# A change to a kernel

A Trainium2 kernel in raw Bass. Each change is traced through the code before it is run; then its result is given, and at the end why.

## The inputs

From the reference program:

~~~python
D_MODEL = 1024
BATCH = 1
SEQ = 256
DEPTH = 4
N_MIXERS = 3
HEAD_DIM = 64
N_HEADS = 12
MIX_WIDTH = N_HEADS * HEAD_DIM
N_MEM = 256
N_MEM_HEADS = 4
MEM_WIDTH = N_MEM_HEADS * HEAD_DIM
ROPE_DIM = HEAD_DIM // 4
ROPE_THETA = 500000.0
POS_OFFSET_RANGE = 8192
IDX_HEADS = 8
IDX_DIM = 64
TOPK_MAX = 256
QBLOCK_A = 64
DIL_PAIRS = ((128, 1), (512, 4), (2048, 16))
B_GROUP_HEADS = 4
B_V_DIM = MIX_WIDTH // B_GROUP_HEADS
MOBA_BLOCK = 256
MOBA_TOPK = 3
QBLOCK_C = 16
D_FF = -(-8 * D_MODEL // (3 * 256)) * 256
ALPHA = (2 * DEPTH) ** 0.25
BETA = (8 * DEPTH) ** -0.25
LN_EPS = 1e-5
WIDTH_A = 3 * MIX_WIDTH + IDX_HEADS * IDX_DIM + IDX_HEADS + IDX_DIM + MEM_WIDTH
WIDTH_BC = 3 * MIX_WIDTH + MEM_WIDTH
DEPTH_2 = 2
PLE_DIM = 256
DA_HEADS = 4
DA_V = 2 * HEAD_DIM
DA_QK = DA_HEADS * 2 * HEAD_DIM
DA_WIDTH = DA_HEADS * DA_V
MLA_HEADS = 8
MLA_NOPE = 64
MLA_ROPE = 32
MLA_V = 64
MLA_Q_RANK = 256
MLA_KV_RANK = 128
MLA_WIDTH = MLA_HEADS * MLA_V
SW_HEADS = 8
SW_KV_HEADS = 2
def setup_inputs(seed=0):
    out = dict(first_inputs(seed))
    for name, value in second_inputs(seed + 1).items():
        if name != "x":
            out[name + "_2"] = value
    return out
def setup_inputs(seed=0):
    import zlib
    import numpy as np
    out = dict(_drawn_inputs(seed))
    spreads = {}
    factors = {'mem_ln_g': 8.0,
     'idx_kn_g': 5.959,
     'idx_kn_b': 6.708,
     'mla_q_norm_2': 5.75,
     'mla_kv_norm_2': 2.772,
     'sw_sinks_2': 5.228}
    for name, (base, spread) in spreads.items():
        noise = np.random.default_rng([zlib.crc32(name.encode()), seed]).standard_normal(out[name].shape)
        drawn = base * np.exp(spread * noise) if base else spread * noise
        out[name] = __import__('jax').numpy.asarray(drawn.astype(out[name].dtype))
    for name, factor in factors.items():
        out[name] = (out[name] * factor).astype(out[name].dtype)
    return out
~~~

## The kernel

This version passes the check below. Parts that the changes do not touch are left out, as marked.

~~~python
import math
from contextlib import ExitStack
import numpy as np
import concourse.bass as bass
from concourse import mybir
F32 = mybir.dt.float32
F32R = mybir.dt.float32r
I32 = mybir.dt.int32
ALU = mybir.AluOpType
ACT = mybir.ActivationFunctionType
AX = mybir.AxisListType
P = 128
T = 2
N = T * P
D = 1024
DEPTH = 4
HD = 64
MIX = 768
HEADS = MIX // HD
MEMW = 256
IDXH = 8
TOPK = min(256, N // 4)
FF = 2816
# ... lines 24 to 27 left out
DA_H, MLA_H, SW_H = 4, 8, 8
MLA_K = 96
BIAS_HEADS = DA_H + SW_H
REL_BUCKETS = 32
NEG = -1e30
SENTINEL = -3e38
SCALE = HD ** -0.5
MLA_SCALE = MLA_K ** -0.5
CAUSAL = 384
FULL = 512
REL_ROW = 384
CHUNK = 512
UK = 2
RAW = 10
# ... lines 42 to 48 stand in the diff
TWO_PI_1 = 6.28125
# ... lines 50 to 55 left out
    rel = 255 - np.arange(REL_ROW)
    n = np.maximum(rel, 0)
    nf = np.maximum(n, 1).astype(np.float32)
    half = REL_BUCKETS // 2
# ... lines 60 to 93 left out
    def __init__(self, eng, kind, it, cost, sem, after, prio, lat, room, inc):
        self.eng = eng
        self.kind = kind
        self.it = it
        self.cost = cost
        self.sem = sem
        self.after = [k for k in after if k is not None]
        self.prio = prio
        self.lat = lat
        self.room = room
        self.inc = inc
        self.seq = 0
        self.n = 0
        self.begin = None
        self.end = None
        self.left = 0
        self.at = 0.0
        self.then = []
        self.release = None
        self.slot = None
        self.held = []
class Batch:
    def __init__(self, moves, dst, split, fed, clear):
        self.moves = moves
        self.dst = dst
        self.split = split
        self.fed = fed
        self.clear = clear
        self.turn = None
        self.hi = None
        self.take = None
class Chunk:
    def __init__(self, acts, k_tiles, col, width, how, dst, eng, clear):
        self.acts = acts
        self.k_tiles = k_tiles
        self.col = col
        self.width = width
        self.how = how
        self.dst = dst
        self.eng = eng
        self.clear = clear
        self.units = []
        self.take = [None, None]
        self.gate = [None, None]
class Unit:
    def __init__(self, u, k0, nk, row, chunk, weight):
        self.u = u
        self.k0 = k0
        self.nk = nk
        self.row = row
        self.chunk = chunk
        self.weight = weight
        self.load = None
        self.split = None
        self.low = None
        self.mm = [None, None]
        self.fed = [None, None]
class Step:
    def __init__(self, q, k, v, out, width=CAUSAL, dv=HD, scale=SCALE, flavour="plain", mask=None,
                 heads_out=None, bias_row=0, block=1, layer=0, mask_at=None, z=None, z_fed=(), banks=None):
        self.q = q
        self.k = k
        self.v = v
        self.out = out
        self.width = width
        self.dv = dv
        self.scale = scale
        self.flavour = flavour
        self.mask = mask
        self.heads_out = heads_out
        self.bias_row = bias_row
        self.block = block
        self.layer = layer
        self.mask_at = mask_at
        self.z = z
        self.z_fed = z_fed
        self.banks = banks
        self.maps = len(q)
        self.turns = 1 if flavour == "dilated" else len(q)
# ... lines 173 to 178 stand in the diff
        self.logits = None
        self.top = None
        self.probs = None
        self.combine = None
        self.normal = [None, None]
        self.turn = [None, None]
        self.take = [None, None]
        self.values = None
        self.out_hi = None
        self.scaled = None
        self.outputs = None
# ... lines 190 to 199 stand in the diff
        self.add = None
class Gain:
    def __init__(self, j, g, b):
        self.j = j
        self.g = g
        self.b = b
        self.load = None
        self.need = 0
        self.rest = None
class Stage:
    def __init__(self, fn, fed, t=None, layer=None, src=None, dst=None, low=None, z=None, gain=None, half=None,
                 banks=None, keep=False):
        self.fn = fn
        self.fed = fed
        self.t = t
        self.layer = layer
        self.src = src
        self.dst = dst
        self.low = low
        self.z = z
        self.gain = gain
        self.half = half
        self.banks = banks
        self.keep = keep
def pe_cost(width):
    return width / 2.4 + 14
class Plan:
    def __init__(self):
        self.tasks = []
        self.units = []
# ... lines 230 to 236 stand in the diff
    def task(self, eng, kind, it, cost, sem, after=(), prio=1, lat=0, room=None, inc=1):
        k = Task(eng, kind, it, cost, sem, after, prio, lat, room, inc)
        k.seq = len(self.tasks)
        self.tasks.append(k)
        return k
    def arrange(self):
# ... lines 243 to 270 left out
        while left:
# ... lines 272 to 295 left out
            if k.sem is not None:
                count[k.sem] = count.get(k.sem, 0) + k.inc
# ... lines 298 to 300 left out
            for f in k.then:
                f.at = max(f.at, k.end + k.lat + (CROSS if f.eng != k.eng else 0))
                f.left -= 1
# ... lines 304 to 315 stand in the diff
    def split_batch(self, moves, dst, fed, clear=()):
        b = Batch(moves, dst, True, fed, [c for c in clear if c is not None])
        b.turn = self.task("PE", "turn_in", b, 110 * len(moves), "t_ready", [*fed, *b.clear], prio=0,
                           room=("tps", [(0,), (1,)]))
        b.hi = self.task("ACT", "batch_hi", b, 590, "t_hi", [b.turn, *b.clear], prio=0)
        b.take = self.task("DVE", "take", b, 690, "t_taken", [b.hi], prio=0)
        b.turn.release = b.take
        return b
    def tile_batches(self, source, k0, nk, dst, d0, t, fed, clear=()):
        out = []
        for k in range(0, nk, 4):
            m = min(4, nk - k)
            b = self.split_batch([(source, t, (k0 + k + j) * P, P) for j in range(m)], (dst, d0 + k, m, P, t), fed, clear)
            for j in range(m):
                self.fed[dst][t][d0 + k + j] = b.take
            out.append(b)
        return out
    def head_batches(self, source, cols, width, dst, d0, fed, clear=()):
        out = []
        for i in range(0, len(cols), 2):
            pair = cols[i:i + 2]
            moves = [(source, t, c, width) for c in pair for t in range(T)]
            b = Batch(moves, (dst, d0 + i, len(pair), width, None), False, fed, [c for c in clear if c is not None])
            b.turn = self.task("PE", "turn_in", b, 110 * len(moves), "t_ready", [*fed, *b.clear], prio=0,
                               room=("tps", [(0,), (1,)]))
            b.take = self.task("DVE", "take", b, 690, "t_taken", [b.turn, *b.clear], prio=0)
            b.turn.release = b.take
            out.append(b)
        return out
    def open_chunk(self, weight, k_tiles, acts, spec, fed=((), ()), clear=((), ()), banks=None, hold=((), ()),
                   rows=None, gains=None):
        col, width, how, dst = spec
        eng = "ACT" if how in ("silu", "sigmoid") else "DVE"
        ch = Chunk(acts, k_tiles, col, width, how, dst, eng, [[c for c in clear[t] if c is not None] for t in range(T)])
        banks = banks or BANKS
        base = 2 if acts == "s2" else 0
# ... lines 352 to 392 left out
    def attention(self, steps, qk, score_banks, clear=()):
        for i, s in enumerate(steps):
# ... lines 395 to 398 left out
            s.qk = qk[i] if isinstance(qk, dict) else qk
# ... lines 400 to 406 stand in the diff
                after += [*b2.turn[:b2.turns], b2.combine]
# ... lines 408 to 444 left out
    def stage(self, cost, fn, fed, prio=1, **kw):
        return self.task("DVE", "stage", Stage(fn, fed, **kw), cost, "stage", fed, prio=prio)
def plan(w):
    p = Plan()
    def lin(weight, k_tiles, acts, specs, **kw):
# ... lines 450 to 456 stand in the diff
            st = dict(t=t, gain=gain, banks=banks, keep=keep)
            first = p.task("DVE", "stage", Stage(fn + "_scale", fed[t], **st), scale, None, fed[t], prio=0)
            halves = []
            for half in range(2):
                one = p.stage(apply, fn, [gain.load, first, *also[t]], prio=0, half=half, **st)
                halves.append(one)
# ... lines 463 to 498 stand in the diff
        qm = 2888 if kind == 0 else 2304
# ... lines 500 to 512 stand in the diff
            last = lin(win, 8, "x", [(2816, 328, "index_keys", (src, 2816))], clear=[u_clear] * T)[0]
            ri = []
            for t in range(T):
                bank = last.units[0].mm[t]
# ... lines 517 to 534 stand in the diff
                                 room=("ops", [(0,), (1,)]))
                gr.relu = p.task("ACT", "index_relu", gr, 600, "index_relu", [gr.turn], prio=0)
                gr.add = p.task("DVE", "index_add", gr, 450 * len(gr.heads), "index_added",
                                [gr.relu, groups[i - 1].add if i else None, *takes([last])], prio=0)
# ... lines 539 to 548 stand in the diff
            vq += copy([v_a], banks=[[(3,)], [(3,)]] if kind == 1 else [[(0,)], [(1,)]])
            qm_taken = takes(vq[:1])
            clear_qk = [p.steps[-1].scores]
        x_used = p.used["x"][1]
        qk = []
        for i in range(0, 6, 2):
            for dst, col in (("QT", P * i), ("KT", MIX + P * i)):
# ... lines 556 to 562 stand in the diff
        if kind == 1:
            steps = []
# ... lines 565 to 577 left out
        steps = [pair(6 + i, i, "MKV", MEMW + P * i, width=FULL, banks=[(2, 3), (0, 1)]) for i in range(2)] + steps
        for s in steps:
            if s.width != FULL:
                s.fed = takes(vq)
# ... lines 582 to 591 stand in the diff
                      rows=MIXED)
# ... lines 593 to 597 left out
        silu = up = None
        turned = [None, None]
        for i, (c, n) in enumerate(widths):
            silu = lin(w["w_gate_up"][l], 8, "x", [(c, n, "silu", ("G",))],
                       clear=[[up.take[t]] if up else [last_values] for t in range(T)])[0]
            up = lin(w["w_gate_up"][l], 8, "x", [(FF + c, n, "up", i)], fed=[[silu.take[t]] for t in range(T)],
                     clear=[[turned[t]] for t in range(T)])[0]
            for t in range(T):
                turned[t] = p.tile_batches("H", 0, n // P, "h", c // P, t, [up.take[t]])[-1].turn
        g = p.gain("ln2_g", "ln2_b", l)
        down = lin(w["w_down"][l], FF // P, "h", [(c, n, "residual", c) for c, n in column_chunks(0, D)])
        u_clear = [down[-1].units[-1].mm[1]]
        fed = [[ch.take[t] for ch in down] for t in range(T)]
# ... lines 611 to 615 left out
    da, low, qm, keys, vm = ("U", 2048, 0), ("U", 928, 4096), ("U", 768, 0), ("U", 768, 1536), ("U", 512, 3072)
    sw, sw_z, sw_k = ("U", 768, 5952), ("U", 512, 1536), ("U", 256, 2560)
    ple_rows, ple_out = ("U", 256, 3072), ("U", D, 0)
    for l in range(DEPTH_2):
# ... lines 620 to 630 left out
        def copy(src, at, cols, how="copy", clear=(), **kw):
            return lin(win, 8, "x", [(c, n, how, (src, at + c - cols[0][0])) for c, n in cols],
                       clear=[[*u_clear, *clear]] * T, **kw)
# ... lines 634 to 652 left out
        steps = [Step(q=[(i, HD * m, HD) for m in range(2)], k=[(i, HD * m, HD) for m in range(2)],
                      v=[(da, 1024 + P * i)] * 2, out=P * i, dv=P, flavour="differential", mask="bias",
                      heads_out=da, bias_row=i, block=2, layer=l, mask_at=bias, z=(da, 1536), z_fed=gained)
                 for i in range(4)]
        for s in steps:
            s.fed = takes(qkv[2:3])
        p.attention(steps, [b.take for b in q + k], [(2, 3)])
        bq = lin(win, 8, "x", [(C_BQ, 416, "latent", None)], banks=fill)[0]
        latent = []
        for t in range(T):
# ... lines 663 to 669 stand in the diff
        a_turned, branch_a = branch(w["w_br_a_2"], da, gates, True, [steps[-1].outputs])
        used = p.used["s"]
        for t in range(T):
            p.tile_batches(low, 0, 2, "s", 0, t, [latent[t]], used)
# ... lines 674 to 680 stand in the diff
        swc = copy(sw, 0, [(C_CQ, 512)])
# ... lines 682 to 685 left out
        steps = [Step(q=[(2 * i + m, 0, MLA_K) for m in range(2)], k=[(2 * i + m, 0, MLA_K) for m in range(2)],
                      v=[(vm, HD * (2 * i + m)) for m in range(2)], out=P * i, scale=MLA_SCALE,
                      mask="causal", heads_out=qm, block=2, layer=l, mask_at=bias, z=(low, 416), z_fed=takes(bz))
                 for i in range(4)]
        for s in steps:
            s.fed = takes(kvb)
        p.attention(steps, [b.take for b in q + k], [(2, 3)])
# ... lines 693 to 697 left out
        _, branch_b = branch(w["w_br_b_2"], qm, gates, False, [steps[-1].outputs])
# ... lines 699 to 703 left out
        steps = [Step(q=[(i, HD * m, HD) for m in range(2)], k=[(i // 2, HD * m, HD) for m in range(2)],
                      v=[(sw, 640 + HD * (i // 2)) for m in range(2)], out=P * i, flavour="sinks",
                      mask="bias", heads_out=sw, bias_row=2 * i, block=2, layer=l, mask_at=bias, z=(sw_z, 0),
                      z_fed=takes(cz)) for i in range(4)]
        for s in steps:
            s.fed = takes(swc)
        p.attention(steps, [b.take for b in q + k], [(2, 3)])
        gates = gate(2, branch_b, banks=fill)
        ple = p.task("ACT", "load_ple", (l, mla_gone), 500, "ple_landed", [mla_gone], lat=4000, inc=16)
        _, branch_c = branch(w["w_br_c_2"], sw, gates, False, [steps[-1].outputs])
# ... lines 714 to 716 left out
        used = p.used["s"]
# ... lines 718 to 735 left out
        u_clear = [ready[0][-1], ready[1][-1]]
# ... lines 737 to 740 left out
def build(nc, a, out):
    p = plan(a)
    order = p.order
    rel_rows = nc.dram_tensor("rel_rows", [BIAS_HEADS, P, REL_ROW], F32, kind="Internal").ap()
    mem_kv = nc.dram_tensor("mem_kv", [DEPTH, P, T * 512], F32, kind="Internal").ap()
    with ExitStack() as ctx:
        def sb(name, shape, dt=F32):
            return ctx.enter_context(nc.sbuf_tensor(name, shape, dt))
        def sem(name):
            return ctx.enter_context(nc.semaphore(name))
# ... lines 751 to 756 left out
        ctx.enter_context(nc.sbuf_tensor("raw_or_lo", [P, RAW, UK, CHUNK], F32))
        w_hi = sb("w_hi", [P, SPLIT, UK, CHUNK], F32R)
        xT_hi = sb("xT_hi", [P, 8, N], F32R)
        xT_lo = sb("xT_lo", [P, 8, N], F32R)
        x = sb("x_rows", [P, T, D])
        tmp = sb("tmp", [P, T * D])
        gain = sb("gain", [P, 2, 2, D])
# ... lines 764 to 768 left out
        sinks = sb("sinks", [P, 2, SW_H])
        neg_sinks = sb("neg_sinks", [P, 2, SW_H])
        neg_lam = sb("neg_lam", [P, 2])
        trig = sb("trig", [P, 2, T, 24])
        stats = sb("stats", [P, T, 2, 6])
        small = sb("small", [P, 10, 16])
# ... lines 775 to 780 left out
        with att:
# ... lines 782 to 787 stand in the diff
            PT = sba("PT", [P, 2, 512])
        ffn = ExitStack()
        with ffn:
            hT_hi = ffn.enter_context(nc.sbuf_tensor("hT_hi", [P, FF // P, N], F32R))
            hT_lo = ffn.enter_context(nc.sbuf_tensor("hT_lo", [P, FF // P, N], F32R))
            G = ffn.enter_context(nc.sbuf_tensor("G", [P, T, CHUNK], F32))
            H = ffn.enter_context(nc.sbuf_tensor("H", [P, T, CHUNK], F32))
        ctx.enter_context(nc.sbuf_tensor("attention_or_ffn", [P, 7488 + 4096 + 6 * CAUSAL + 1024], F32))
        first = ExitStack()
        with first:
            masks = first.enter_context(nc.sbuf_tensor("masks", [P, 4, CAUSAL], F32))
            selected = first.enter_context(nc.sbuf_tensor("selected", [P, CAUSAL], F32))
            scores = first.enter_context(nc.sbuf_tensor("scores", [P, CAUSAL], F32))
            MKV = first.enter_context(nc.sbuf_tensor("MKV", [P, T * 512], F32))
            KI = first.enter_context(nc.sbuf_tensor("KI", [P, T * P], F32))
# ... lines 803 to 806 left out
        ctx.enter_context(nc.sbuf_tensor("first_or_second", [P, 4 * CAUSAL + 2 * CAUSAL + T * 512 + T * P], F32))
        sT_hi = ctx.enter_context(nc.sbuf_tensor("sT_hi", [P, 4, N], F32R))
        sT_lo = ctx.enter_context(nc.sbuf_tensor("sT_lo", [P, 4, N], F32R))
        acc = ctx.enter_context(nc.psum_tensor("acc", [P, 4, 512], F32))
# ... lines 811 to 817 stand in the diff
            "scores_ready", "logits_ready", "max_ready", "probs_ready", "combined", "pv_ready",
# ... lines 819 to 823 left out
        def rows(src):
            if src == "x":
                return x[:]
            if src == "tmp":
                return tmp[:].rearrange("p (t c) -> p t c", t=T)
            if src == "H":
                return H[:]
            if src == "Y":
                return gain[:, :, 1, :]
            if src == "KI":
                return KI[:].rearrange("p (t c) -> p t c", t=T)
            if src == "MKV":
                return MKV[:].rearrange("p (t c) -> p t c", t=T)
            name, cols, off = src
# ... lines 838 to 850 stand in the diff
                return buf[0:width, d0:d0 + m, :].rearrange("p k n -> p (k n)")
            return buf[0:width, d0:d0 + m, P * t:P * t + P]
# ... lines 853 to 861 left out
        def tile_cols(s, t):
            if s.width == FULL:
                return slice(256 * t, 256 * t + 256)
# ... lines 865 to 887 stand in the diff
                slot = g.j % 2
                if g.j >= 2:
                    for done in p.gains[g.j - 2].rest:
                        sp.wait_ge(S["stage"], done.n)
                name, row = g.g
                src = a[name] if row is None else a[name][row]
                sp.dma_start(gain[:, slot, 0, :], src.partition_broadcast(P)).then_inc(gain_landed[slot], 16)
                if g.b[0]:
                    name, row = g.b
                    src = a[name] if row is None else a[name][row]
                    sp.dma_start(gain[:, slot, 1, :], src.partition_broadcast(P)).then_inc(gain_landed[slot], 16)
            def load_unit(u):
                if u.u >= RAW:
                    sp.wait_ge(S["mm_done"], p.units[u.u - RAW].mm[1].n)
# ... lines 902 to 905 left out
            for k in order["SP"]:
# ... lines 907 to 910 left out
                elif k.kind == "mem":
# ... lines 912 to 918 stand in the diff
                        sp.wait_ge(S["stage"], d.n)
                    sp.dma_start(out[0, P * t:P * t + P, :], x[:, t, :]).then_inc(S["out_landed"], 16)
            sp.wait_ge(S["out_landed"], 16 * T)
# ... lines 922 to 944 left out
        def _(act):
# ... lines 946 to 1009 left out
                    hi, _ = act_tile("mixed", tile)
# ... lines 1011 to 1013 left out
            for k in order["ACT"]:
# ... lines 1015 to 1026 left out
                elif k.kind == "normalise":
# ... lines 1028 to 1043 stand in the diff
                                  .to_broadcast([BIAS_HEADS, P, REL_ROW])).then_inc(S["rel_rows_saved"], 16)
                elif k.kind == "save_mem_kv":
# ... lines 1046 to 1058 stand in the diff
                    for s in over:
                        act.wait_ge(S["logits_ready"], s.logits.n)
                        act.wait_ge(S["pv_ready"], s.values.n)
                    if at_first:
                        act.wait_ge(S["rel_rows_saved"], 16)
                        act.dma_start(causal_2[:], a["c_masks"][:, 0, :]).then_inc(S["bias_landed"], 16)
                    for off, lo, n in ((255, 0, P), (127, P, N)):
                        src = bass.AP(rel_rows.tensor, off + P * REL_ROW * head,
                                      [[REL_ROW - 1, P], [P * REL_ROW, heads], [1, n]])
                        act.dma_start(bias[:, 0:heads, lo:lo + n], src).then_inc(S["bias_landed"], 16)
# ... lines 1069 to 1074 left out
        def _(pe):
# ... lines 1076 to 1085 left out
            def index_scores(k):
                gr = k.it
                pe.wait_ge(S["t_taken"], max(b.take.n for b in gr.qk))
                for h in k.held:
                    pe.wait_ge(S[h.sem], h.n)
                w = P * (gr.t + 1)
# ... lines 1092 to 1099 stand in the diff
                ch = u.chunk
# ... lines 1101 to 1194 left out
        def _(dve):
            v = nc.vector
            chain = [0]
            def link(ins):
                chain[0] += 1
                ins.then_inc(S["dve_chain"], 1)
                dve.wait_ge(S["dve_chain"], chain[0])
# ... lines 1202 to 1281 left out
                return ins
# ... lines 1283 to 1294 stand in the diff
                    v.tensor_scalar(ang[:, t, 0:8], L[:, 512:520], L[:, 540 + t:541 + t], None, ALU.mult)
# ... lines 1296 to 1299 left out
                for i, quarter in enumerate((0.0, 0.25)):
# ... lines 1301 to 1305 left out
                    link(v.scalar_tensor_tensor(out=rr, in0=n_turn, scalar=-TWO_PI_2, in1=rr, op0=ALU.mult, op1=ALU.add))
# ... lines 1307 to 1314 stand in the diff
                                L[0:BIAS_HEADS, 1536:1536 + REL_ROW], ALU.add).then_inc(S["rel_rows_made"], 1)
            def table_lambda():
                dve.wait_ge(S["lambda_exp"], 1)
                for l in range(DEPTH_2):
                    lam_init = 0.8 - 0.6 * math.exp(-0.3 * l)
# ... lines 1320 to 1326 stand in the diff
                dve.wait_ge(gain_landed[slot], g.need)
                return gain[:, slot, 0, :], gain[:, slot, 1, :]
            def take_batch(b):
# ... lines 1330 to 1334 left out
                else:
# ... lines 1336 to 1342 stand in the diff
                dve.wait_ge(S["mm_done"], ch.units[-1].mm[t].n)
                for c in ch.clear[t]:
                    dve.wait_ge(S[c.sem], c.n)
                if ch.how == "copy":
# ... lines 1347 to 1353 stand in the diff
                    to = rows(src)[:, t, col:col + ch.width].rearrange("p (n d) -> p n d", d=size)
                    rest = slice(2 * half, size) if at == 0 else slice(0, at)
# ... lines 1356 to 1368 left out
                elif ch.how == "index_keys":
# ... lines 1370 to 1372 left out
                    v.bn_stats(stats[:, t, 0, :], ps[:, IDXH:IDXH + HD])
# ... lines 1374 to 1380 stand in the diff
                                                op0=ALU.mult, op1=ALU.add))
# ... lines 1382 to 1384 left out
                elif ch.how == "up":
                    dve.wait_ge(S["acc_taken_act"], ch.gate[t].n)
                    ins = v.tensor_tensor(H[:, t, 0:ch.width], G[:, t, 0:ch.width], ps, ALU.mult)
                elif ch.how in ("branch_first", "branch"):
                    dve.wait_ge(S["acc_taken_act"], ch.gate[t].n)
# ... lines 1390 to 1466 left out
                    v.scalar_tensor_tensor(out=rows("tmp")[:, t, HALF[st.half]], in0=in_bank(st), scalar=rs[:, own(t)],
                                           in1=halves(st.gain, st.half)[0], op0=ALU.mult, op1=ALU.mult
                                           ).then_inc(done, 1)
# ... lines 1470 to 1618 left out
                        hi, lo = act_tile("mixed", tile)
# ... lines 1620 to 1642 left out
            for k in order["DVE"]:
# ... lines 1644 to 1661 left out
                elif k.kind == "index_add":
# ... lines 1663 to 1668 stand in the diff
                    table_lambda()
# ... lines 1670 to 1683 left out
~~~

## The check

Each version is built for the chip and then run in the instruction-level simulator with its race detector on. The run must end, and the outputs must be finite and agree with the reference within bounds. A version can fail by a data race, a semaphore race, a deadlock, NaN or inf, wrong values, a read of memory that it has not written, or a refusal by the build. The simulator fills memory that was never written with NaN and refuses most reads of bytes that still belong to an earlier tile. The race detector takes semaphore waits and drains, with what follows from them, as order. Queue order serves between TensorE's matmuls and transposes, except in the row-tile case below; on another engine it does not order a compute instruction's write after an earlier compute instruction's read, whatever the distance. It also counts as data races, when nothing orders them, two engines on one PSUM bank and 32-partition quadrant, reads included; two matmuls from different row tiles of one tiling mode into one bank and quadrant; and two Pool instructions in which different Q7 cores both read or both write the same 16 partitions, the cores being counted from each operand's start partition. A wait on an engine's compute instruction covers its earlier compute instructions. Most reads of SBUF or PSUM bytes last written under another tensor's name are refused, padding included.

## Change 1, to the kernel above

~~~diff
--- before.py
+++ after.py
@@ -42,7 +42,9 @@
 SPLIT = 8
 LAG = 5
 CROSS = 120
-PROLOGUE = 14
+FIRST_CONSTANTS = 3
+CONSTANTS = 11
+STAGED = 6288
 BANKS = [[(0,), (2,)], [(1,), (3,)]]
 MIXED = {0: 6, 2: 0, 4: 2, 6: 4}
 ANY = [[(0,), (2,), (1,), (3,)], [(1,), (3,), (0,), (2,)]]
@@ -173,6 +175,7 @@
         self.s = 0
         self.i = 0
         self.qk = []
+        self.apart = []
         self.fed = []
         self.clear = []
         self.scores = None
@@ -190,10 +193,12 @@
         self.before = None
         self.before2 = None
 class IndexGroup:
-    def __init__(self, t, heads, src):
+    def __init__(self, t, heads, src, queries, keys):
         self.t = t
         self.heads = heads
         self.src = src
+        self.queries = queries
+        self.keys = keys
         self.qk = []
         self.turn = None
         self.relu = None
@@ -230,7 +235,7 @@
         self.gains = []
         self.steps = []
         self.fed = {"x": [[None] * 8 for _ in range(T)], "h": [[None] * (FF // P) for _ in range(T)],
-                    "s": [[None] * 4 for _ in range(T)], "mixed": [[None] * 8 for _ in range(T)]}
+                    "s": [[None] * 4 for _ in range(T)], "mixed": [[None] * 8 for _ in range(T)], "m": [[None] * 8 for _ in range(T)]}
         self.used = {"x": [None, None], "s": [None, None]}
         self.order = {}
         self.gain_slot = [0, 0]
@@ -304,12 +309,12 @@
                 if not f.left:
                     ready[f.eng].append(f)
             left -= 1
-    def gain(self, name_g, name_b, row):
+    def gain(self, name_g, name_b, row, behind=None):
         g = Gain(len(self.gains), (name_g, row), (name_b, row))
         slot = g.j % 2
         self.gain_slot[slot] += 32 if name_b else 16
         g.need = self.gain_slot[slot]
-        free = self.gains[g.j - 2].rest if g.j >= 2 else []
+        free = [*(self.gains[g.j - 2].rest if g.j >= 2 else []), behind]
         g.load = self.task("SP", "gain", g, 1000 * (2 if name_b else 1), None, after=free, lat=6000)
         self.gains.append(g)
         return g
@@ -400,7 +405,7 @@
             b1, b2 = s.before, s.before2
             wide = s.width * s.maps
             s.scores = self.task("PE", "scores", s, 450 * s.maps, "scores_ready",
-                                 [*s.qk, b1.scores if i else None], prio=0,
+                                 [*s.qk, *s.apart, b1.scores if i else None], prio=0,
                                  room=("acc", s.banks or score_banks))
             after = [s.scores, s.mask_at]
             if b2 is not None:
@@ -450,7 +455,7 @@
         return [p.open_chunk(weight, k_tiles, acts, spec, **kw) for spec in specs]
     def takes(chunks):
         return [ch.take[t] for ch in chunks for t in range(T)]
-    def norm_tiles(fn, gain, fed, source, chunks=None, keep=False, also=((), ()), scale=2400, apply=1600):
+    def norm_tiles(fn, gain, fed, source, chunks=None, keep=False, also=((), ()), scale=2400, apply=1600, acts="x"):
         done = []
         for t in range(T):
             banks = [ch.units[0].mm[t] for ch in chunks] if chunks else None
@@ -463,36 +468,43 @@
                 if chunks and not keep:
                     banks[half].release = one
                 if source is not None:
-                    p.tile_batches(source, 4 * half, 4, "x", 4 * half, t, [one], [p.used["x"][t]])
+                    clear = [p.used["x"][t]] if acts == "x" else []
+                    p.tile_batches(source, 4 * half, 4, acts, 4 * half, t, [one], clear)
             done.append(halves)
         gain.rest = [halves[1] for halves in done]
         return done
     def keep_rows(chunks, done):
         return [[p.task("ACT", "keep_x", (chunks[i].units[0].mm[t], t, i, done[t][i]), 600, "x_kept", [done[t][i]],
                         prio=0) for i in range(2)] for t in range(T)]
-    mem = p.task("SP", "mem", None, 3000, "mem_landed", lat=2500, inc=16)
-    g = p.gain("mem_ln_g", "mem_ln_b", None)
-    norm_tiles("mem_norm", g, [[mem]] * T, "tmp", scale=3800)
-    mem_chunks = []
-    saved = None
-    for l in range(DEPTH):
-        mem_chunks += lin(w["w_mem_kv"][l], 8, "x", [(0, 512, "mem_kv", l)])
-    for l in range(DEPTH):
-        saved = p.task("ACT", "save_mem_kv", (l, mem_chunks[l]), 500, "mem_kv_saved", [*takes(mem_chunks[l:l + 1]), saved],
-                       lat=4000, inc=16)
-    x_in = p.task("SP", "x", None, 3000, "x_landed", [p.units[1].load], lat=2500, inc=16)
+    x_in = []
     for t in range(T):
-        p.tile_batches("x", 0, 8, "x", 0, t, [x_in], [p.used["x"][t]])
-    prologue = p.task("ACT", "prologue", None, 8000, "prologue_landed", prio=-1, lat=3000, inc=16 * PROLOGUE)
-    lam = p.task("DVE", "table_angles", None, 5000, "angles", [prologue])
-    trig = p.task("ACT", "table_sin", lam, 3500, "trig_done", [lam])
-    rel = p.task("PE", "table_rel", None, 400, "rel_ready", [prologue], room=("ops", [(0,)]))
+        x_in.append(p.task("SP", "x", t, 1500, f"x_landed{t}", x_in[-1:], prio=-1, lat=2500, inc=16))
+        p.tile_batches("x", 0, 8, "x", 0, t, [x_in[t]], [])
+    angles_in = p.task("ACT", "first_constants", None, 2500, "angles_landed", prio=-1, lat=2500,
+                       inc=16 * FIRST_CONSTANTS)
+    angles = p.task("DVE", "table_angles", None, 4500, "angles", [angles_in], prio=0)
+    trig = p.task("ACT", "table_sin", None, 1600, "trig_done", [angles], prio=0)
+    constants = p.task("SP", "constants", None, 500 * CONSTANTS, "prologue_landed", x_in, lat=6000, inc=16 * CONSTANTS)
+    mem = p.task("SP", "mem", None, 3000, "mem_landed", [constants], lat=2500, inc=16)
+    g = p.gain("mem_ln_g", "mem_ln_b", None, mem)
+    norm_tiles("mem_norm", g, [[mem]] * T, "tmp", scale=3800, acts="m")
+    rel = p.task("PE", "table_rel", None, 400, "rel_ready", [constants], room=("ops", [(0,)]))
     rel_rows = p.task("DVE", "table_rel_rows", rel, 600, "rel_rows_made", [rel])
     rel.release = rel_rows
-    rel_saved = p.task("ACT", "save_rel_rows", rel_rows, 500, "rel_rows_saved", [rel_rows], lat=25000, inc=16)
-    lambdas = p.task("DVE", "table_lambda", trig, 1500, "lambda_done", [trig])
-    last_values = None
-    u_clear = [saved]
+    rel_saved = p.task("ACT", "save_rel_rows", rel_rows, 500, "rel_rows_saved", [rel_rows], lat=20000, inc=16)
+    terms = p.task("DVE", "table_terms", None, 1200, "lambda_terms", [constants])
+    powers = p.task("ACT", "table_exp", None, 1600, "lambda_exp", [terms])
+    lambdas = p.task("DVE", "table_lambda", None, 700, "lambda_done", [powers])
+    def memory_products():
+        saved, chunks = None, []
+        for l in range(DEPTH):
+            chunks += lin(w["w_mem_kv"][l], 8, "m", [(0, 512, "mem_kv", l)], clear=[[saved]] * T)
+            if l:
+                saved = p.task("ACT", "save_mem_kv", (l, chunks[l]), 500, "mem_kv_saved", takes(chunks[l:]),
+                               lat=4000, inc=16)
+        return takes(chunks[:1]), saved, chunks[-1].units[-1].mm[1]
+    last_values = mem_values = None
+    u_clear = []
     for l in range(DEPTH):
         kind, j = l % 3, l // 3
         width = 3144 if kind == 0 else 2560
@@ -500,13 +512,14 @@
         win = (w["w_in_a"], w["w_in_b"], w["w_in_c"])[kind][j]
         src = ("U", width, 0)
         v_a = (2 * MIX, 512)
-        mkv = p.task("ACT", "load_mem_kv", (l, last_values), 500, "mem_kv_landed", [saved, last_values], lat=4000,
-                     inc=16)
+        if l:
+            mkv = [p.task("ACT", "load_mem_kv", (l, mem_values), 500, "mem_kv_landed", [saved, mem_values], lat=4000,
+                          inc=16)]
         def copy(cols, **kw):
             return lin(win, 8, "x", [(c, n, "copy", (src, c)) for c, n in cols], clear=[u_clear] * T, **kw)
         def turned_heads(cols):
             return lin(win, 8, "x", [(c, n, "rope", (src, c)) for c, n in cols], clear=[u_clear] * T,
-                       fed=[[lambdas]] * T)
+                       fed=[[trig]] * T)
         mask = None
         if kind == 0:
             idx = turned_heads([(2304, 512)])
@@ -517,18 +530,24 @@
                 st = dict(t=t, src=src, layer=j, banks=[bank])
                 scale = p.task("DVE", "stage", Stage("index_keys_scale", [last.take[t]], **st), 2600, None,
                                [last.take[t]], prio=0)
-                ri.append(p.stage(1700, "index_keys", [scale, lambdas], prio=0, **st))
+                ri.append(p.stage(1700, "index_keys", [scale, trig, terms], prio=0, **st))
                 bank.release = ri[t]
             scores_before = p.steps[-1].scores if p.steps else None
-            qk = p.head_batches(src, [2304 + P * i for i in range(4)], P, "QT", 0, takes(idx), [scores_before])
-            qk += p.head_batches("KI", [0], P, "KT", 0, ri, [scores_before])
+            queries, keys = ("QT", "KT") if l else ("IQ", "IK")
+            qk = p.head_batches(src, [2304 + P * i for i in range(4)], P, queries, 0, takes(idx), [scores_before])
+            qk += p.head_batches("KI", [0], P, keys, 0, ri, [scores_before])
+            memory_used = None
+            vq = copy([v_a])
+            if not l:
+                mkv, saved, memory_used = memory_products()
             chunks = turned_heads([(0, 512), (512, 512), (1024, 512)])
             groups = []
             for t in range(T):
                 per_bank = 512 // (P * (t + 1))
                 for h in range(0, IDXH, 2 * per_bank):
                     for half in range(2):
-                        groups.append(IndexGroup(t, list(range(h + half, h + 2 * per_bank, 2)), src))
+                        groups.append(IndexGroup(t, list(range(h + half, h + 2 * per_bank, 2)), src,
+                                                 queries, keys))
             for i, gr in enumerate(groups):
                 gr.qk = qk
                 gr.turn = p.task("PE", "index", gr, 900, "index_ready", [b.take for b in qk], prio=0,
@@ -539,10 +558,9 @@
                 gr.turn.release = gr.add
             best = p.stage(8000, "top_k", [groups[-1].add, rel_saved], src=(0, 4))
             mask = p.stage(9000, "top_k", [best], src=(4, 8))
-            vq = copy([v_a])
             vq += copy([(2048, 256)], banks=[[(0,)], [(1,)]])
             qm_taken = takes([last])
-            clear_qk = [groups[-1].turn]
+            clear_qk = [memory_used or groups[-1].turn]
         else:
             vq = copy([(2048, 512)])
             chunks = turned_heads([(0, 512), (512, 512), (1024, 512)])
@@ -556,7 +574,7 @@
                 fed = sorted({c // CHUNK for c in (col, col + 2 * P - 1)})
                 qk += p.head_batches(src, [col, col + P], P, dst, i, takes([chunks[c] for c in fed]), clear_qk)
         mem_qk = p.head_batches(src, [qm, qm + P], P, "QT", 6, qm_taken, clear_qk)
-        mem_qk += p.head_batches("MKV", [0, P], P, "KT", 6, [mkv], clear_qk + u_clear)
+        mem_qk += p.head_batches("MKV", [0, P], P, "KT", 6, mkv, clear_qk)
         def pair(i, at, src, col, **kw):
             return Step(q=[(i, HD * m, HD) for m in range(2)], k=[(i, HD * m, HD) for m in range(2)],
                         v=[(src, col + HD * m, HD, m, 0, HD * m) for m in range(2)], out=[(0, at, 0, P)], **kw)
@@ -582,10 +600,12 @@
             if any(out[1] >= 4 for out in s.out):
                 s.clear = [x_used]
         n = len(steps)
+        if not l:
+            steps[0].apart = [groups[-1].turn, rel_rows, lambdas]
         p.attention(steps, {i: [b.take for b in (mem_qk if i < 2 else qk)] for i in range(n)}, banks)
-        last_values = steps[-1].values
+        last_values, mem_values = steps[-1].values, steps[1].values
         scored = steps[-1].logits
-        g = p.gain("ln1_g", "ln1_b", l)
+        g = p.gain("ln1_g", "ln1_b", l, vq[-1].units[-1].load)
         spec = [(c, n, "residual", c) for c, n in column_chunks(0, D)]
         if kind == 1:
             out = lin(w["w_out"][l], 8, "mixed", spec[:1], banks=[[(3,)], [(0,), (1,), (2,)]], hold=[[vq[-1].units[-1].mm[1]], [scored]],
@@ -663,7 +683,7 @@
             bank = bq.units[0].mm[t]
             st = dict(t=t, src=low, layer=l, banks=[bank])
             scale = p.task("DVE", "stage", Stage("latent_scale", [bq.take[t]], **st), 3600, None, [bq.take[t]], prio=0)
-            latent.append(p.stage(1500, "latent", [scale, lambdas, *u_clear], prio=0, **st))
+            latent.append(p.stage(1500, "latent", [scale, trig, *u_clear], prio=0, **st))
             bank.release = latent[t]
         bz = copy(low, 416, [(C_BZ, 512)], "silu", banks=fill)
         gates = gate(0, None, banks=ANY)
@@ -674,7 +694,7 @@
             p.tile_batches(low, 2, 1, "s", 2, t, [latent[t]], used)
         gone = [*a_turned, steps[-1].values]
         qb = lin(w["mla_w_qb_2"][l], 2, "s", [(c, 384, "rope_q", (qm, c)) for c in (0, 384)],
-                 clear=[gone] * T, fed=[[lambdas]] * T)
+                 clear=[gone] * T, fed=[[trig]] * T)
         kvb = lin(w["mla_w_kvb_2"][l], 1, "s2", [(c, 512, "keys", (keys, vm, c // P)) for c in (0, 512)],
                   clear=[gone] * T)
         turned_k = [p.stage(500, "latent_keys", [latent[t], *gone], t=t, src=low, dst=keys) for t in range(T)]
@@ -782,6 +802,10 @@
             def sba(name, shape, dt=F32):
                 return att.enter_context(nc.sbuf_tensor(name, shape, dt))
             U = sba("U", [P, 7488])
+            memory = ExitStack()
+            with memory:
+                mT_hi = memory.enter_context(nc.sbuf_tensor("mT_hi", [P, 8, N], F32R))
+                mT_lo = memory.enter_context(nc.sbuf_tensor("mT_lo", [P, 8, N], F32R))
             QT = sba("QT", [P, 8, N])
             KT = sba("KT", [P, 8, N])
             L = sba("L", [P, 2 * 3 * CAUSAL])
@@ -811,7 +835,7 @@
         tps = ctx.enter_context(nc.psum_tensor("tps", [P, 2, 512], F32))
         ops = ctx.enter_context(nc.psum_tensor("ops", [P, 2, 512], F32))
         S = {n: sem(n) for n in (
-            "ident_landed", "prologue_landed", "x_landed", "mem_landed", "lambda_terms", "lambda_exp", "lambda_done",
+            "ident_landed", "angles_landed", "prologue_landed", "x_landed0", "x_landed1", "mem_landed", "lambda_terms", "lambda_exp", "lambda_done",
             "angles", "trig_done", "rel_ready", "rel_rows_made", "rel_rows_saved", "mem_kv_saved",
             "mem_kv_landed", "bias_landed", "ple_landed", "out_landed", "hi_ready", "lo_ready",
             "mm_done", "acc_taken_dve", "acc_taken_act", "t_ready", "t_hi", "t_taken", "stage",
@@ -838,13 +862,16 @@
             buf = {"U": U, "tmp": tmp}[name]
             return buf[:, off:off + T * cols].rearrange("p (t c) -> p t c", t=T)
         def act_split(name):
-            return {"x": (xT_hi, xT_lo, 0), "h": (hT_hi, hT_lo, 0), "s": (sT_hi, sT_lo, 0),
+            return {"x": (xT_hi, xT_lo, 0), "m": (mT_hi, mT_lo, 0), "h": (hT_hi, hT_lo, 0), "s": (sT_hi, sT_lo, 0),
                     "s2": (sT_hi, sT_lo, 2)}[name]
         def act_tile(name, k):
             if name == "mixed":
                 name = "s" if k < 4 else "x"
             hi, lo, off = act_split(name)
             return hi[:, off + k], lo[:, off + k]
+        def heads_of(name):
+            return {"QT": QT[:], "KT": KT[:], "IQ": PT[:].rearrange("p j (k n) -> p (j k) n", n=N),
+                    "IK": L[:, 2048:2304].rearrange("p (k n) -> p k n", n=N)}[name]
         def batch_dst(b, buf):
             _, d0, m, width, t = b.dst
             if t is None:
@@ -865,23 +892,25 @@
             return slice(0, P) if t == 0 else slice(P, CAUSAL)
         def token_col(v):
             return v.rearrange("o (t p) -> p (o t)", p=P)
+        ANGLES = [
+            (L[:, 512:536], a["c_inv"]),
+            (L[:, 536:538].bitcast(I32), token_col(a["positions"])),
+            (L[:, 538:540].bitcast(I32), token_col(a["positions_2"])),
+        ]
         PRO = [
             (masks[:], a["c_masks"]),
             (knorm[:, :, 0, :], a["idx_kn_g"].partition_broadcast(P)),
             (knorm[:, :, 1, :], a["idx_kn_b"].partition_broadcast(P)),
+            (L[0:REL_BUCKETS, 1024:1024 + BIAS_HEADS], a["rel_bias_2"]),
+            (L[0:REL_BUCKETS, 1152:1152 + REL_ROW], a["c_onehot"]),
+            (L[0:BIAS_HEADS, 1536:1536 + REL_ROW], a["c_relmask"]),
+            (L[:, 0:512], a["da_lambda_2"].rearrange("l f d -> (l f d)").partition_broadcast(P)),
             (subln[:], a["da_subln_2"].partition_broadcast(P)),
             (qnorm[:], a["mla_q_norm_2"].partition_broadcast(P)),
             (kvnorm[:], a["mla_kv_norm_2"].partition_broadcast(P)),
             (sinks[:], a["sw_sinks_2"].partition_broadcast(P)),
-            (L[:, 0:512], a["da_lambda_2"].rearrange("l f d -> (l f d)").partition_broadcast(P)),
-            (L[:, 512:536], a["c_inv"]),
-            (L[:, 536:538].bitcast(I32), token_col(a["positions"])),
-            (L[:, 538:540].bitcast(I32), token_col(a["positions_2"])),
-            (L[0:REL_BUCKETS, 1024:1024 + BIAS_HEADS], a["rel_bias_2"]),
-            (L[0:REL_BUCKETS, 1152:1152 + REL_ROW], a["c_onehot"]),
-            (L[0:BIAS_HEADS, 1536:1536 + REL_ROW], a["c_relmask"]),
         ]
-        assert len(PRO) == PROLOGUE
+        assert len(ANGLES) == FIRST_CONSTANTS and len(PRO) == CONSTANTS
         @block.sync
         def _(sp):
             def load_gain(g):
@@ -912,7 +941,11 @@
                     sp.dma_start(rows("tmp"), a["mem"][0].rearrange("(t p) d -> p t d", p=P)
                                  ).then_inc(S["mem_landed"], 16)
                 elif k.kind == "x":
-                    sp.dma_start(x[:], a["x"][0].rearrange("(t p) d -> p t d", p=P)).then_inc(S["x_landed"], 16)
+                    t = k.it
+                    sp.dma_start(x[:, t, :], a["x"][0, P * t:P * t + P, :]).then_inc(S[f"x_landed{t}"], 16)
+                elif k.kind == "constants":
+                    for dst, src in PRO:
+                        sp.dma_start(dst, src).then_inc(S["prologue_landed"], 16)
                 elif k.kind == "store":
                     t, done = k.it
                     for d in done:
@@ -1028,16 +1061,17 @@
                     normalise(*k.it)
                 elif k.kind == "output_hi":
                     output_hi(k.it)
-                elif k.kind == "prologue":
+                elif k.kind == "first_constants":
                     with nc.allow_non_contiguous_dma(reason="the positions, one to a partition"):
-                        for dst, src in PRO:
-                            act.dma_start(dst, src).then_inc(S["prologue_landed"], 16)
+                        for dst, src in ANGLES:
+                            act.dma_start(dst, src).then_inc(S["angles_landed"], 16)
                 elif k.kind == "table_sin":
-                    act.wait_ge(S["lambda_terms"], 1)
-                    nc.scalar.activation(small[:, 0, 4:8], small[:, 0, 0:4], ACT.Exp).then_inc(S["lambda_exp"], 1)
                     act.wait_ge(S["angles"], 1)
                     nc.scalar.activation(trig[:].rearrange("p s t f -> p (s t f)"), L[:, 640:736],
                                          ACT.Sin).then_inc(S["trig_done"], 1)
+                elif k.kind == "table_exp":
+                    act.wait_ge(S["lambda_terms"], 1)
+                    nc.scalar.activation(small[:, 0, 4:8], small[:, 0, 0:4], ACT.Exp).then_inc(S["lambda_exp"], 1)
                 elif k.kind == "save_rel_rows":
                     act.wait_ge(S["rel_rows_made"], 1)
                     act.dma_start(rel_rows, selected[0:BIAS_HEADS, :].unsqueeze(1)
@@ -1046,13 +1080,11 @@
                     l, ch = k.it
                     for t in range(T):
                         act.wait_ge(S["acc_taken_dve"], ch.take[t].n)
-                    act.dma_start(mem_kv[l], U[:, 1024 * l:1024 * l + 1024]).then_inc(S["mem_kv_saved"], 16)
+                    act.dma_start(mem_kv[l], U[:, STAGED:STAGED + 1024]).then_inc(S["mem_kv_saved"], 16)
                 elif k.kind == "load_mem_kv":
                     l, used = k.it
-                    if used is None:
-                        act.wait_ge(S["mem_kv_saved"], 16 * DEPTH)
-                    else:
-                        act.wait_ge(S["pv_ready"], used.n)
+                    act.wait_ge(S["mem_kv_saved"], 16 * l)
+                    act.wait_ge(S["pv_ready"], used.n)
                     act.dma_start(MKV[:], mem_kv[l]).then_inc(S["mem_kv_landed"], 16)
                 elif k.kind == "load_bias":
                     head, heads, at_first, over = k.it
@@ -1092,8 +1124,8 @@
                 for i, h in enumerate(gr.heads):
                     base = HD * (h % 2)
                     ins = nc.tensor.matmul(ops[:, k.slot[0], w * i:w * i + w],
-                                           QT[base:base + HD, h // 2, P * gr.t:P * gr.t + P],
-                                           KT[base:base + HD, 0, 0:w], start=True, stop=True)
+                                           heads_of(gr.queries)[base:base + HD, h // 2, P * gr.t:P * gr.t + P],
+                                           heads_of(gr.keys)[base:base + HD, 0, 0:w], start=True, stop=True)
                 ins.then_inc(S["index_ready"], 1)
             def products(k):
                 u, t = k.it
@@ -1283,12 +1315,7 @@
             def pairs(heads, half):
                 return heads.rearrange("p n (m f) -> p n m f", m=2, f=half)
             def table_angles():
-                dve.wait_ge(S["prologue_landed"], 16 * len(PRO))
-                lf = L[:, 0:512].rearrange("p (l f d) -> p l f d", l=2, f=4)
-                pr = L[:, 768:1024].rearrange("p (l f d) -> p l f d", l=2, f=2)
-                link(v.tensor_tensor(pr, lf[:, :, 0:4:2, :], lf[:, :, 1:4:2, :], ALU.mult))
-                v.tensor_reduce(small[:, 0, 0:4], pr.rearrange("p l f d -> p (l f) d"), AX.X,
-                                ALU.add).then_inc(S["lambda_terms"], 1)
+                dve.wait_ge(S["angles_landed"], 16 * len(ANGLES))
                 link(v.tensor_copy(L[:, 540:544], L[:, 536:540].bitcast(I32)))
                 ang = L[:, 544:592].rearrange("p (t f) -> p t f", t=T)
                 for t in range(T):
@@ -1307,8 +1334,15 @@
                     link(v.scalar_tensor_tensor(out=rr, in0=n_turn, scalar=-TWO_PI_3, in1=rr, op0=ALU.mult, op1=ALU.add))
                     if i:
                         link(v.tensor_scalar(rr, rr, math.pi / 2, None, ALU.add))
-                link(v.tensor_scalar(neg_sinks[:], sinks[:], -1.0, None, ALU.mult))
                 v.tensor_scalar(r, r, PI_INSIDE, -PI_INSIDE, ALU.min, ALU.max).then_inc(S["angles"], 1)
+            def table_terms():
+                dve.wait_ge(S["prologue_landed"], 16 * len(PRO))
+                v.tensor_scalar(neg_sinks[:], sinks[:], -1.0, None, ALU.mult)
+                lf = L[:, 0:512].rearrange("p (l f d) -> p l f d", l=2, f=4)
+                pr = L[:, 768:1024].rearrange("p (l f d) -> p l f d", l=2, f=2)
+                link(v.tensor_tensor(pr, lf[:, :, 0:4:2, :], lf[:, :, 1:4:2, :], ALU.mult))
+                v.tensor_reduce(small[:, 0, 0:4], pr.rearrange("p l f d -> p (l f) d"), AX.X,
+                                ALU.add).then_inc(S["lambda_terms"], 1)
             def table_rel_rows():
                 dve.wait_ge(S["rel_ready"], 1)
                 v.tensor_tensor(selected[0:BIAS_HEADS, :], ops[0:BIAS_HEADS, 0, 0:REL_ROW],
@@ -1320,7 +1354,6 @@
                     link(v.tensor_tensor(small[:, 0, 8 + l:9 + l], small[:, 0, 5 + 2 * l:6 + 2 * l],
                                          small[:, 0, 4 + 2 * l:5 + 2 * l], ALU.subtract))
                     ins = v.tensor_scalar(neg_lam[:, l:l + 1], small[:, 0, 8 + l:9 + l], lam_init, None, ALU.subtract)
-                dve.wait_ge(S["trig_done"], 1)
                 ins.then_inc(S["lambda_done"], 1)
             def gains(g):
                 slot = g.j % 2
@@ -1336,7 +1369,7 @@
                     dve.wait_ge(S["t_ready"], b.turn.n)
                     for c in b.clear:
                         dve.wait_ge(S[c.sem], c.n)
-                    ins = v.tensor_copy(batch_dst(b, {"QT": QT, "KT": KT}[b.dst[0]]), ps)
+                    ins = v.tensor_copy(batch_dst(b, heads_of(b.dst[0])), ps)
                 ins.then_inc(S["t_taken"], 1)
             def take_half(ch, t):
                 ps = acc[:, ch.units[0].mm[t].slot[0], 0:ch.width]
@@ -1347,7 +1380,7 @@
                     src, col = ch.dst
                     ins = v.tensor_copy(rows(src)[:, t, col:col + ch.width], ps)
                 elif ch.how in ("rope", "rope_q"):
-                    dve.wait_ge(S["lambda_done"], ch.gate[t].n)
+                    dve.wait_ge(S["trig_done"], ch.gate[t].n)
                     src, col = ch.dst
                     size, at, half, f0 = (HD, 0, 8, 0) if ch.how == "rope" else (MLA_K, HD, 16, 8)
                     heads = ps.rearrange("p (n d) -> p n d", d=size)
@@ -1374,7 +1407,7 @@
                     ins = v.tensor_copy(to[:, IDXH + HD:], ps[:, IDXH + HD:])
                 elif ch.how == "mem_kv":
                     l = ch.dst
-                    ins = v.tensor_copy(rows(("U", 512, 1024 * l))[:, t, :], ps)
+                    ins = v.tensor_copy(rows(("U", 512, STAGED) if l else "MKV")[:, t, :], ps)
                 elif ch.how == "residual":
                     c = slice(ch.dst, ch.dst + ch.width)
                     link(v.scalar_tensor_tensor(out=ps, in0=x[:, t, c], scalar=ALPHA, in1=ps,
@@ -1663,6 +1696,8 @@
                     index_add(k.it)
                 elif k.kind == "table_angles":
                     table_angles()
+                elif k.kind == "table_terms":
+                    table_terms()
                 elif k.kind == "table_rel_rows":
                     table_rel_rows()
                 elif k.kind == "table_lambda":
~~~

### Trace

1. Hunks in order.
- Constants: PROLOGUE becomes FIRST_CONSTANTS=3 and CONSTANTS=11; STAGED=6288.
- Step gains `apart`; IndexGroup gains `queries` and `keys`; `p.fed` gains "m".
- `gain` takes `behind`; scores tasks also follow `s.apart`; `norm_tiles` takes `acts`.
- Opening: x in two DMAs (`x_landed0`, `x_landed1`), constants split between ACT and SP, the memory norm goes to mT, new `table_terms` and `table_exp`.
- Memory products move into layer 0; layer 0's go straight to MKV, later ones through U at STAGED to DRAM.
- `load_mem_kv` only for l≥1, after `mem_values`.
- Layer 0's index heads go to IQ (PT) and IK (L 2048:2304); `clear_qk` uses `memory_used`.
- The MKV to KT batch: clear `clear_qk + u_clear` becomes `clear_qk`.
- `mem_values = steps[1].values`; ln1's gain load goes behind a weight load.
- `lambdas` becomes `trig` in rope and latent feeds.
- mT_hi and mT_lo in a nested stack after U; semaphores, `act_split`, `heads_of`, DMA lists and table functions follow.

2. Are the DMA counts right? ANGLES has 3 entries and `table_angles` waits 48. PRO has masks, two knorm, three rel, lambda, subln, qnorm, kvnorm and sinks, which is 11, and `table_terms` waits 176. The assert holds. Each x half has its own semaphore, so no sum of 16s mixes two transfers.

3. Does anything read knorm, sinks or masks before they land? `index_keys` now follows `terms`, and `table_terms` runs `dve.wait_ge(S["prologue_landed"], 16 * len(PRO))`. Every later DVE instruction is past that wait. neg_lam comes from `lambdas`, which is in `steps[0].apart`, so the plan puts it before the first scores. Closed.

4. Rope waits `S["trig_done"], ch.gate[t].n`, and its feed is now `trig`, whose sem is trig_done with count 1. The name and the count agree. `table_sin` waits angles 1 and `table_exp` waits lambda_terms 1, so the removed trig_done wait in `table_lambda` costs that function nothing; it reads only `small`.

5. Index operands in layer 0. PT is [P,2,512], viewed as 4 tiles of 256; batches write d0=0 and d0=2. L has 2304 columns, so 2048:2304 is one tile of 256. The constants in L end at 1536+384=1920, so IK is clear of them. Could attention's logits overwrite IK while index matmuls read it? `steps[0].apart` holds `groups[-1].turn`; PE completes matmuls in program order, as the Trainium skill's TensorE page states, so a logits instruction waiting on scores_ready is behind them. The index_relu destination is left out and is not guessed at.

6. Memory staging. Layer 0's U takes 2·3144=6288 columns; STAGED 6288 + 1024 = 7312 ≤ 7488. Products l=1, 2, 3 carry `clear=[[saved]]`; l=1 has None and l=2 waits the first save. Saves therefore finish one at a time, and `wait_ge(S["mem_kv_saved"], 16 * l)` at l=1 means 16 from save 1 alone. At l=3 it is 48, which is all three. Closed by the clear on each staged product.

7. mT against QT and KT. mT_hi and mT_lo are 2048 columns each, laid over the same 4096 columns as QT and KT. Layer 0's heads clear on `memory_used`, the last matmul that reads mT, and QT and KT are written before attention reads them under their own names. IQ and IK keep index work off those bytes meanwhile. Closed.

8. MKV in layer 0: take writes MKV under its own name, `mkv = takes(chunks[:1])` holds both t, and the batch's turn is fed by both.

9. MKV in layers 1 to 3: the load waits for `steps[1].values`, the second memory step, which is the last read of MKV in that layer. The reload is safe for MKV itself, but it now lands during the previous layer's attention rather than after it.

10. What then holds back the KT write in layer 1? The line is `p.head_batches("MKV", [0, P], P, "KT", 6, mkv, clear_qk)`. For kind 1, `clear_qk = [p.steps[-1].scores]`, the last scores of layer 0. The removed `u_clear` was `[down[-1].units[-1].mm[1]]`, the last matmul of layer 0's FFN. The MKV source does not come from U, so the U copies' clears do not delay it. The batch's turn has prio 0 and depends only on the load and those scores.

11. Do KT tiles 6 and 7 share bytes with the FFN? Attention stack in columns: U 0..7488, QT ..9536, KT 9536..11584, so tiles 6 and 7 are 11072..11584. FFN stack: hT_hi 22·256=5632, hT_lo 5632..11264, G 11264..12288. Tile 6 meets hT_lo's last tile (11008..11264) and the first 64 columns of G; tile 7 lies inside G, t=0, columns 64..320. Yes.

12. Run it. Layer 0's last scores finish; MKV for layer 1 is loaded or nearly so (lat 4000 after step 1). The turn becomes ready while softmax, values, w_out and ln1 are still to come. The take copies K into KT 6 and 7. Then layer 0's FFN writes G by silu in every column chunk, and hT_lo tile 21 in the last. Layer 1's memory steps read KT 6 and 7, whose bytes were last written as G and hT_lo. The K values are gone.

13. Is that a race first? With the take before ln1 on DVE, the silu follows ln1 through DVE, PE transposes, matmuls and mm_done, so G's write is ordered after KT's. Layer 1's scores come after those FFN writes. On that order the result is a refused read. If the take slid into the FFN, it would be an unordered overlap of KT with G. The body of `arrange` is left out, but prio 0 and early readiness favour the first.

14. Layer 2, also outside the index branch, has the same exposure. Layer 3 is kind 0, and its `clear_qk` is `groups[-1].turn`, which follows U copies cleared by `u_clear`, so that layer is covered.

15. Weighing: counts, constants, staging and layer 0 hold on the printed lines. The dropped `u_clear` lets K be stored in bytes the FFN still has to use. The forecast is a refused read of KT bytes last written under FFN names, with a data race as the second possibility.

Verdict before the run: it reads memory that it has not written, or goes out of bounds (chance of passing: 12 in 100).

### Result

The version read memory that it had not written, or went out of bounds.

~~~text
RuntimeError: Attempt to read data for sbuf tensor KT (id: 35) accessed memory that's potentially conflicting with
  - hT_lo (line 816, 
~~~

## Trying a fix

Steps 10 to 12 found it: KT tile 6 meets hT_lo tile 21. The message is cut after hT_lo's line. The MKV batch needs `u_clear`. Save 3 reads U 6288:7312 while hT_lo, from 5632, overlaps it; the first silu must clear on `saved`.

~~~diff
--- before.py
+++ after.py
@@ -575,5 +575,5 @@
                 qk += p.head_batches(src, [col, col + P], P, dst, i, takes([chunks[c] for c in fed]), clear_qk)
         mem_qk = p.head_batches(src, [qm, qm + P], P, "QT", 6, qm_taken, clear_qk)
-        mem_qk += p.head_batches("MKV", [0, P], P, "KT", 6, mkv, clear_qk)
+        mem_qk += p.head_batches("MKV", [0, P], P, "KT", 6, mkv, clear_qk + u_clear)
         def pair(i, at, src, col, **kw):
             return Step(q=[(i, HD * m, HD) for m in range(2)], k=[(i, HD * m, HD) for m in range(2)],
@@ -620,5 +620,5 @@
         for i, (c, n) in enumerate(widths):
             silu = lin(w["w_gate_up"][l], 8, "x", [(c, n, "silu", ("G",))],
-                       clear=[[up.take[t]] if up else [last_values] for t in range(T)])[0]
+                       clear=[[up.take[t]] if up else [last_values, saved] for t in range(T)])[0]
             up = lin(w["w_gate_up"][l], 8, "x", [(FF + c, n, "up", i)], fed=[[silu.take[t]] for t in range(T)],
                      clear=[[turned[t]] for t in range(T)])[0]
~~~

The turn and take of K now follow the previous FFN's last matmul, so KT 6 and 7 stay K until scores read them; layer 0 has an empty `u_clear`. The early turn's wait on the MKV load may have hidden save 3's read of U, and the silu clear covers that directly. It rests on the left-out ACT branch waiting its clears generically. The index_relu target and a rearranged schedule remain open risks. Chance of passing: 80 in 100.

The patched version passed the check.

The pass confirms that the patch cures the refused read, though it was not run on a chip. The `saved` clear was not tested alone, and no message showed that risk. "must clear on `saved`" is too strong: a wait before the first `hT_lo` write would do. Its reliance on the left-out ACT branch is a guess. Layer 1's load waits for a count of only 16, which is save 1, so the load's own wait does not cover save 3. K's copy gives up its overlap with the previous FFN; after layer 0 the `saved` clear is redundant.

## Why change 1 failed

The rule that decides comes from the check: most reads of SBUF or PSUM bytes last written under another tensor's name are refused. Before the change `u_clear`, the previous FFN's last matmul, stood on the MKV batch, and the load waited for the previous layer's last values.

By the code the buffers share bytes, so a chip would use FFN values as keys (not run).

The trace in hindsight. The forecast was right and by the real cause; steps 10 to 12 decided it, and their columns recount correctly. Step 6 is false where it says "Closed by the clear on each staged product": those clears only hold a staged product behind the save before it, and nothing there waits for the last save. The last save reads U 6288 to 7312, inside `hT_lo`'s 5632 to 11264, and layer 1's load waits for only 16, so no printed wait on the save's own count holds layer 0's FFN behind it. Step 15 rests on step 6 where it says that staging and layer 0 hold on the printed lines. Steps 12 and 13 leaned on the left-out `arrange` for timing; the result settles their doubt for the refused read.

To carry over. When a load is allowed earlier or a clear is dropped, check every buffer that shares bytes with the copy's destination, not only its source, and find the wait that keeps the write behind the other buffer's last use.
